# A change to a kernel

A Trainium2 kernel in Tile. Each change is traced through the code before it is run; then its result is given, and at the end why.

## The inputs

From the reference program:

~~~python
D_MODEL = 1024
BATCH = 1
SEQ = 256
DEPTH = 2
DEC_BATCH = 8
DEC_SEQ = 8
PAST_LEN = 2048
PAGE_SIZE = 128
EPS = 1e-6
POOL_WINDOWS = (2, 4, 8, 16)
POOL_GROUPS = 4
POOL_GROUP_DIM = D_MODEL // 8
POOL_WIDTH = POOL_GROUPS * POOL_GROUP_DIM
POOL_BUF = 15
MLA_HEADS = 8
QK_NOPE = 64
QK_ROPE = 32
V_HEAD = 64
Q_LORA = 384
KV_LORA = 256
MLA_WIDTH = MLA_HEADS * V_HEAD
MLA_SCALE = (QK_NOPE + QK_ROPE) ** -0.5
ROPE_THETA = 10000.0
Q_BLOCK = 128
DN_HEADS = 8
DN_DK = 64
DN_DV = 64
DN_KEY_WIDTH = DN_HEADS * DN_DK
DN_WIDTH = DN_HEADS * DN_DV
CONV_W = 4
CONV_CH = 2 * DN_KEY_WIDTH + DN_WIDTH
DN_CHUNK = 64
N_BRANCH = 3
IN_SPLITS = (POOL_WIDTH, POOL_WIDTH,
             Q_LORA, KV_LORA, QK_ROPE, MLA_WIDTH,
             CONV_CH, DN_WIDTH, DN_HEADS, DN_HEADS,
             N_BRANCH * D_MODEL)
IN_WIDTH = sum(IN_SPLITS)
kernel_name = 'hybrid_pool_mla_gdn_step'
~~~

The reference program's inputs, by name, type and shape:

~~~text
x_prompt: float32 [1, 256, 1024]
x_sample: float32 [8, 8, 1024]
cache_kv_latent: float32 [2, 160, 128, 256]
cache_k_rope: float32 [2, 160, 128, 32]
state_pool: float32 [2, 8, 15, 512]
state_conv: float32 [2, 8, 3, 1536]
state_delta: float32 [2, 8, 8, 64, 64]
page_table: int32 [8, 16]
norm_g: float32 [2, 1024]
w_in: float32 [2, 1024, 7344]
pool_mix: float32 [2, 4, 128, 128]
pool_scale: float32 [2, 512]
q_norm_g: float32 [2, 384]
w_uq: float32 [2, 384, 768]
kv_norm_g: float32 [2, 256]
w_uk: float32 [2, 256, 8, 64]
w_uv: float32 [2, 256, 8, 64]
conv_w: float32 [2, 4, 1536]
a_log: float32 [2, 8]
dt_bias: float32 [2, 8]
dn_norm_g: float32 [2, 64]
w_br_pool: float32 [2, 512, 1024]
w_br_mla: float32 [2, 512, 1024]
w_br_dn: float32 [2, 512, 1024]
w_out: float32 [2, 1024, 1024]
final_norm_g: float32 [1024]
~~~

## The kernel

This version passes the check below. Parts that the changes do not touch are left out, as marked.

~~~python
import math
from contextlib import ExitStack, contextmanager
import numpy as np
import concourse.bass as bass
import concourse.bacc as _bacc
import concourse.tile as _tile
from concourse import mybir
from concourse.bass_utils import run_bass_kernel_spmd as _run
F32 = mybir.dt.float32
F32R = mybir.dt.float32r
I32 = mybir.dt.int32
AF = mybir.ActivationFunctionType
ALU = mybir.AluOpType
AX = mybir.AxisListType
PSUM = bass.MemoryType.PSUM
DM, TP, TS, T = 1024, 256, 64, 320
NB, NS, NPAGE, PAGE = 8, 8, 16, 128
EPS = 1e-6
SCALE = 96 ** -0.5
NEG = -1e30
WINDOWS = (2, 4, 8, 16)
C_POOL, C_ZPOOL, C_Q, C_KV, C_KR, C_ZMLA = 0, 512, 1024, 1408, 1664, 1696
C_QKV, C_ZDN, C_BETA, C_ALPHA, C_GATE = 2208, 3744, 4256, 4264, 4272
WRAW = 4
RQ = 1
FT, FU, FN = 3, 1, 2
KVB = 8
WSP = 2
THB = 2
NG = 12
ORD0 = (4, 5)
# ... lines 32 to 39 stand in the diff
        full = np.zeros((128, a.shape[1]), np.float32)
        full[: a.shape[0]] = a
        at[name] = (sum(c.shape[1] for c in cols), a.shape[1])
        cols.append(full)
    p = np.arange(128)
    eye = np.eye(128, dtype=np.float32)
    add("ident", eye)
    add("bones", (p[:, None] // 64 == p[None, :] // 64).astype(np.float32))
    add("ones", np.ones((128, 128), np.float32))
    add("sel2", eye[:, :64] + eye[:, 64:])
    diag = np.where(p[None, :] <= p[:, None], 0.0, NEG).astype(np.float32)
    add("causal", np.concatenate([diag, np.zeros((128, 128), np.float32), diag], axis=1))
    s = p % 8
    win = np.full((128, 112), NEG, np.float32)
    for half in range(2):
        r = slice(64 * half, 64 * half + 64)
        win[r, 48 + 8 * half : 56 + 8 * half] = np.where(np.arange(8)[None, :] <= s[r, None], 0.0, NEG)
    add("win", win)
    add("bm", (np.arange(128)[:, None] % 64 // 8 == np.arange(8)[None, :]).astype(np.float32))
    add("okv", np.stack([p % 8 * 4 + a for a in range(4)], axis=1).astype(np.float32))
    add("okr", (p % 8).astype(np.float32)[:, None])
    j, i = p[:, None] % 64, np.arange(64)[None, :]
# ... lines 62 to 86 left out
    pos = np.concatenate([np.arange(TP), np.tile(2048 + np.arange(NS), NB)]).astype(np.float32)
# ... lines 88 to 94 left out
CONST, CAT = _constants()
C_P1, C_ROPE = CAT["rst"][0], CAT["cos"][0]
def trunk(tc, I, O, layers=2):
    nc = tc.nc
    ctx = ExitStack()
    mult, add, sub, amax, amin = ALU.mult, ALU.add, ALU.subtract, ALU.max, ALU.min
    pool = lambda name, **k: ctx.enter_context(tc.tile_pool(name=name, bufs=1, **k))
    per = pool("per")
    banks, wcfg = {}, {}
    @contextmanager
    def phase(name, psum, side="left"):
        with tc.tile_pool(name=name, bufs=1, side=side, reuse_waits="tile") as sb, tc.tile_pool(name=name + "_ps", bufs=1, space=PSUM, reuse_waits="tile") as pp:
# ... lines 107 to 117 left out
    def enter(*a, **k):
        st = ExitStack()
        return st, st.enter_context(phase(*a, **k))
    cst = per.tile([128, C_P1], F32, name="cst")
    parts = [cst, None, None]
    nc.scalar.dma_start(cst[:, :384], I["consts"][:, :384])
    def c(n):
        k, w = CAT[n]
        i = (k >= C_P1) + (k >= C_ROPE)
        k -= (0, C_P1, C_ROPE)[i]
        return parts[i][:, k : k + w]
    ident, ones, bones, sel2 = c("ident"), c("ones"), c("bones"), c("sel2")
    epsc = per.tile([128, 5], F32, name="epsc")
    for k, v in enumerate((EPS, math.log(0.125), math.log(0.5), 1.0, 0.0)):
        nc.gpsimd.memset(epsc[:, k : k + 1], v)
    eps_b, ln8_b, lnk_b, one_b, zero_b = (epsc[:, k : k + 1] for k in range(5))
    tt = nc.vector.tensor_tensor
    stt = nc.vector.scalar_tensor_tensor
    act = nc.scalar.activation
    def bc(ap, shape):
        return ap.to_broadcast(shape)
    idx, idr = [], []
    kv_src = I["cache_kv_latent"].rearrange("l n (r s) c -> (l n r) (s c)", s=4)
    kr_src = I["cache_k_rope"].rearrange("l n (r s) c -> (l n r) (s c)", s=16)
    def load_w(src, nk, n):
        raw = per.tile([128, 8, 128], F32, tag="wraw", name="wraw", bufs=WRAW)
# ... lines 144 to 150 stand in the diff
        wl = wp.tile([128, 8, 128], F32R, tag="wl", name="wl", bufs=n)
        h, lo = wh[:, :nk, :], wl[:, :nk, :]
        if view:
            h, lo = view(h), view(lo)
# ... lines 155 to 161 stand in the diff
            i = act(h, x, AF.Copy)
            tt(lo, x, h.bitcast(F32), sub)
        else:
            i = act(h, x, AF.Copy, scale=scale)
            stt(lo, x, scale, h.bitcast(F32), mult, sub)
        return i
    def mm3(out, w, x, nk, first=0):
        wh, wl = w
        xh, xl = x
        if l == 0 and turn[0] <= WLP:
            for k in range(nk):
                nc.tensor.matmul(out, wh[:, k, :], xh[:, first + k, :], start=k == 0, stop=False)
                nc.tensor.matmul(out, wh[:, k, :], xl[:, first + k, :], start=False, stop=False)
            for k in range(nk):
                nc.tensor.matmul(out, wl[:, k, :], xh[:, first + k, :], start=False, stop=k == nk - 1)
            return
        for k in range(nk):
            nc.tensor.matmul(out, wh[:, k, :], xh[:, first + k, :], start=k == 0, stop=False)
            nc.tensor.matmul(out, wh[:, k, :], xl[:, first + k, :], start=False, stop=False)
            nc.tensor.matmul(out, wl[:, k, :], xh[:, first + k, :], start=False, stop=k == nk - 1)
    def open1(l):
        pec, ptc = ExitStack(), ExitStack()
        pe = pec.enter_context(tc.tile_pool(name=f"pe_{l}", bufs=1, side="right", reuse_waits="tile"))
        p1c, p1 = enter(f"p1_{l}", dict(zip(("pj", "A", "B", "M"), K["p1"])))
        pt = ptc.enter_context(tc.tile_pool(name=f"pt_{l}", bufs=1, reuse_waits="tile"))
        return pec, pe, p1c, p1, ptc, pt
    K = KS[0]
    opened = open1(0)
    _, _, _, p1, _, pt = opened
# ... lines 191 to 193 left out
    for _ in range(WARM):
        nc.tensor.matmul(idle[:, :256], zero[:, :128], zero, start=True, stop=True)
    xnat = []
    for t, src in enumerate((I["x_prompt"][0, :128], I["x_prompt"][0, 128:], I["x_sample"].rearrange("b s d -> (b s) d"))):
# ... lines 198 to 202 left out
    nc.scalar.dma_start(g8, I["norm_g"][0].rearrange("(k p) -> k p", p=128))
    ahead = []
    def thin(l):
        raw = per.tile([128, 8, 128], F32, tag="wraw", name="wraw", bufs=WRAW)[:, :, :72]
        nc.gpsimd.memset(raw[:, :, 40:64], 0.0)
        with nc.allow_non_contiguous_dma(reason="thin columns"):
            for col, n, at in ((C_KR, 32, 0), (C_BETA, 8, 32), (C_ALPHA, 8, 64)):
                nc.sync.dma_start(raw[:, :, at : at + n], I["w_in"][l][:, col : col + n].rearrange("(k p) n -> p k n", p=128))
        return raw
    def load_conv(l):
        old = [pt.tile([128, 2, 4, 64], F32, tag="AT", name="old", bufs=3).rearrange("p c q i -> p (c q i)") for _ in range(3)]
        conv_old = I["state_conv"][l].rearrange("b j c -> (b j) c")
# ... lines 215 to 218 left out
    for ct in ORD0[:1]:
        ahead.append(load_w(I["w_in"][0][:, conv_col(ct) : conv_col(ct) + 128], 8, 128))
    old0 = load_conv(0)
    for ct in ORD0[1:]:
        ahead.append(load_w(I["w_in"][0][:, conv_col(ct) : conv_col(ct) + 128], 8, 128))
    small0 = thin(0)
    prm, adt = [], []
    def load_prm(l, nat, qs, after=None):
        r, k = 0, 0
        def rows(src, n, c0=0, step=True):
            nonlocal r, k
            qs[k % len(qs)].dma_start(nat[r : r + n, c0 : c0 + src.shape[1]], src)
            k += 1
            r += n if step else 0
        rows(I["norm_g"][l].rearrange("(k p) -> k p", p=128), 8)
        rows(I["pool_scale"][l].rearrange("(k p) -> k p", p=128), 4)
        rows(I["q_norm_g"][l].rearrange("(k p) -> k p", p=128), 3)
        rows(I["kv_norm_g"][l].rearrange("(k p) -> k p", p=128), 2)
        rows(I["conv_w"][l].rearrange("j (k p) -> (j k) p", p=128), 48)
        rows(I["dn_norm_g"][l : l + 1, :], 1, step=False)
        rows(I["dn_norm_g"][l : l + 1, :], 1, 64)
        rows(I["final_norm_g"].rearrange("(k p) -> k p", p=128), 8)
# ... lines 241 to 248 left out
        with nc.allow_non_contiguous_dma(reason="16 scalars"):
            qs[0].dma_start(ad[64:72, 0:1], I["a_log"][l].rearrange("(h o) -> h o", o=1))
            qs[-1].dma_start(ad[64:72, 1:2], I["dt_bias"][l].rearrange("(h o) -> h o", o=1))
        with tc.issue_after(after.ins) if after else ExitStack():
# ... lines 253 to 285 left out
    b = ps("M", "g8")
# ... lines 287 to 289 left out
    xT = p1.tile([128, 8, T], F32, tag="kv5", name="xT", bufs=1)
    tags = [t for t in XT for _ in range(banks["n"][t])]
# ... lines 292 to 297 left out
    for k in range(8):
# ... lines 299 to 303 left out
        stt(xn[1][:, k, :], b[:, :T], g0[:, k : k + 1], h.bitcast(F32), mult, sub)
# ... lines 305 to 321 left out
    def rstd(pq, tiles, dim, tag):
        b = ps("M", "ss")
# ... lines 324 to 335 left out
    for l in range(layers):
        turn[0], K = 0, KS[l]
        P = prm[l]
        g_norm, g_ps, g_q, g_kv = P[:, 0:8], P[:, 8:12], P[:, 12:15], P[:, 15:17]
        g_conv, g_dn, g_fin = P[:, 17:65], P[:, 65:66], P[:, 66:74]
        pec, pe, p1c, p1, ptc, pt = opened if l == 0 else open1(l)
        hkv = pe.tile([128, 2, T], F32, name="hkv")
        chunk = {}
        def proj(col):
            w = split_w(ahead.pop(0) if ahead else load_w(I["w_in"][l][:, col : col + 128], 8, 128), 8)
            b = ps(chunk.get("tag", "pj"), "pj")
            mm3(b[:, :T], w, xn, 8)
            return b[:, :T]
        zs = [None] * 12
        def zproj(i, col):
            b = proj(col)
            z = per.tile([128, T], F32, tag="zs", name="zs", bufs=12)
            tt(z, b, rn, mult)
            t = per.tile([128, T], F32, tag="th", name="th", bufs=THB)
            act(t, z, AF.Tanh, scale=0.5)
            stt(z, t, 1.0, z, add, mult)
            zs[i] = z
# ... lines 358 to 367 stand in the diff
            tt(t, b[:, :T], rn, mult)
            act(t, t, AF.Tanh, scale=0.5)
            early[n, m] = t
        rn_s = rn[:, TP:].rearrange("p (b i) -> p b i", i=8)
        stT = pt.tile([128, 12, 24], F32, name="stT")
        b = ps(STB, "stT")
        old = old0 if l == 0 else load_conv(l)
        spn = pt.tile([128, 8, 64], F32, tag="ATm", name="spn", bufs=3).rearrange("p a b -> p (a b)")[:120]
        nc.sync.dma_start(spn, I["state_pool"][l].rearrange("b j c -> (b j) c"))
        for i in range(12):
            (pin if l == 0 else lambda i: i)(nc.tensor.transpose(b[:, i * 24 : i * 24 + 24], old[i // 4][:24, i % 4 * 128 : i % 4 * 128 + 128], ident[:24, :24]))
        nc.vector.tensor_copy(stT, b[:, :288].rearrange("p (i n) -> p i n", n=24))
        cnew = pt.tile([128, 12, 32], F32, name="cnew")
        mixw = pt.tile([128, 4, 128], F32, name="mixw")
        nc.scalar.dma_start(mixw, I["pool_mix"][l].rearrange("g c d -> c g d"))
        spT = pt.tile([128, 480], F32, name="spT")
        b = ps("A", "spT")
        for g in range(4):
            nc.tensor.transpose(b[:, g * 120 : g * 120 + 120], spn[:, g * 128 : g * 128 + 128], ident[:120, :120])
        act(spT, b[:, :480], AF.Copy)
        def conv(ct):
            b = proj(C_QKV + ct * 128)
# ... lines 390 to 416 left out
        def bt(ck, n, k):
            return bc(tok[:, ck : ck + n, 4 * k : 4 * k + 4].unsqueeze(3), [128, n, 4, 64])
        qk = [pt.tile([128, 4, T], F32, name="kk"), p1.tile([128, 4, T], F32, name="qq")]
        l2, done = {}, {}
        def unit(a, p):
# ... lines 422 to 427 left out
            b = ps("M", "l2")
            nc.tensor.matmul(b[:, :T], bones, sq, start=True, stop=True)
            act(l2[a][:, p, :], b[:, :T], AF.Copy)
        def unit_norm(a, after=None):
            with tc.issue_after(after.ins) if after else ExitStack():
# ... lines 433 to 440 left out
        nc.sync.dma_start(parts[1], I["consts"][:, C_P1:C_ROPE])
        if l == 0:
            nc.sync.dma_start(cst[:, 384:], I["consts"][:, 384:C_P1])
        w = split_w(small, 8, lambda w: w[:, :, :72])
# ... lines 445 to 448 left out
        SM = pt.tile([128, T], F32, name="SM")
# ... lines 450 to 465 left out
        gc = SM[64:72, :]
        nc.vector.tensor_tensor_scan(gc, c("rst")[64:72, :], al[64:72, :], 0.0, mult, add)
        act(SM[0:8, :], gc, AF.Exp)
        gcp = gc[:, :TP].rearrange("p (c i) -> p c i", i=64)
        gcs = gc[:, TP:].rearrange("p (c i) -> p c i", i=8)
# ... lines 471 to 474 left out
        tt(t1p, bc(gcp[:, :, 63:64], [8, 4, 64]), gcp, sub)
        tt(t1s, bc(gcs[:, :, 7:8], [8, 8, 8]), gcs, sub)
        act(SM[96:104, :], t1[64:72, :], AF.Exp)
        b = ps("M", "tok")
# ... lines 479 to 481 left out
        tok = p1.tile([128, 5, 16], F32, name="tok")
# ... lines 483 to 486 left out
        b = ps("M", "el")
        for p in range(4):
            nc.tensor.matmul(b[:, p * 12 : p * 12 + 12], c("delt")[32:40, p * 128 : p * 128 + 128], EG[32:40, :], start=True, stop=True)
        el4 = p1.tile([128, 4, 12], F32, name="el")
# ... lines 491 to 499 left out
        def pooling(g):
# ... lines 501 to 521 left out
            stt(d[:, :TP], cur[:, 15:271], 1.0 / win, U[:, 15:271], mult, sub)
            stt(d[:, TP:].rearrange("p (b i) -> p b i", i=8), cs[:, :, 15:], 1.0 / win, Us[:, :, 15:], mult, sub)
            tt(d[:, :16], cur[:, 15:31], c("invcnt")[:, 16 * g : 16 * g + 16], mult)
            tt(d[:, :16], d[:, :16], U[:, 15:31], sub)
# ... lines 526 to 537 left out
        def pool_out():
            nc.gpsimd.dma_start(O["p_pool"][l, 0], pout[49:64, :])
            nc.sync.dma_start(O["s_pool"][l][:, 0:7, :], I["state_pool"][l][:, 8:15, :])
            for bb in range(NB):
                nc.gpsimd.dma_start(O["s_pool"][l, bb, 7:15, :], pout[64 + 8 * bb : 72 + 8 * bb, :])
        def tables():
            load_prm(1, pt.tile([128, 512], F32, tag="c6", name="nat", bufs=1)[:80, :128], (nc.sync,))
            ptab = per.tile([128, NB], I32, name="ptab")
            with nc.allow_non_contiguous_dma(reason="page table, 4 KB once"):
                for t in range(8):
                    nc.sync.dma_start(ptab.rearrange("(q t) b -> q t b", t=8)[:, t, :], I["page_table"].rearrange("b q -> q b"))
            n_pool = I["cache_kv_latent"].shape[1]
            for ll in range(layers):
# ... lines 551 to 553 left out
                ix = per.tile([128, 4, NB], I32, name=f"idx{ll}")
                for a in range(4):
                    nc.vector.tensor_scalar(ix[:, a, :], ptab, 32.0, off[:, a : a + 1], mult, add)
                ir = per.tile([128, NB], I32, name=f"idr{ll}")
# ... lines 558 to 564 left out
        def late_tables():
            with tc.issue_after(done[0].ins) if TA else ExitStack():
# ... lines 567 to 569 left out
        fillers = [fillers[i] for i in K["fo"]]
        gated = [lambda p=p: zproj(8 + p, C_ZDN + 128 * p) for p in range(4)]
        gated += [lambda i=i: zproj(4 + i, C_ZMLA + 128 * i) for i in range(4)]
        for z, at in zip(gated, K["zp"]):
# ... lines 574 to 578 left out
        def fill(n=1, tag="pj"):
            chunk["tag"] = tag
            for _ in range(n):
                if fillers:
                    fillers.pop(0)()
            chunk["tag"] = "pj"
        qkT = p1.tile([128, 5, 4, 64], F32, name="qkT")
        WT = p1.tile([128, 5, 4, 64], F32, name="WT")
        ATs, TSs, Ds = [], [], []
        a8 = pt.tile([128, 20, 8], F32, name="a8")
        def products(out, a, c0, n, D):
            KK = ps("A", "KK")[:, : n * 256].rearrange("p (c q i) -> p c q i", c=n, q=4)
            for i in range(n):
                tk = slice((c0 + i) * 64, (c0 + i) * 64 + 64)
# ... lines 593 to 595 left out
        fill(K["kk"][0])
        for t, c0, n in tts:
            G = ps("B", "G")
            Gd = pt.tile([128, 2, 4, 64], F32, tag="ATm", name="Gd", bufs=3)
            for i in range(n):
                tk = slice((c0 + i) * 64, (c0 + i) * 64 + 64)
                nc.gpsimd.tensor_tensor(
                    Gd[64:72, i], c("delt")[64:72, 0:256].rearrange("p (q i) -> p q i", q=4), bc(gc[:, tk].unsqueeze(1), [8, 4, 64]), mult,
                )
            nc.tensor.matmul(G[:, : n * 256], c("delt")[64:72, 256:384], Gd[64:72, :n].rearrange("p c q i -> p (c q i)"), start=True, stop=True)
            D = qkT[:, c0 : c0 + n]
            mk = c("mask_p") if t < 2 else c("mask_s")
            for i in range(n):
                nc.gpsimd.tensor_tensor(D[:, i], bc(mk.unsqueeze(1), [128, 4, 64]), bt(c0 + i, 1, 2)[:, 0], sub)
            tt(D, D, G[:, : n * 256].rearrange("p (c q i) -> p c q i", c=n, q=4), add)
            act(D, D, AF.Exp)
            nc.gpsimd.tensor_tensor(D, D, bt(c0, n, 1), mult)
            AT = pt.tile([128, 2, 4, 64], F32, tag="AT", name="AT", bufs=3)[:, :n]
            products(AT, 0, c0, n, D)
            fill(K["kk"][t + 1])
# ... lines 616 to 618 left out
            nc.vector.tensor_reduce(a8[:, 4 * c0 : 4 * c0 + 4 * n], x.rearrange("p u (b i) -> p u i b", i=8), AX.X, add)
            ATs.append(AT.rearrange("p c q i -> p (c q) i"))
        for _ in range(K["ga"]):
            gate("pj")
# ... lines 623 to 625 left out
        tt(R[:, :, 7:], bc(c("eye8")[:, 7:].unsqueeze(1), [128, 20, 1]), a8[:, :, 7:], sub)
        for k in range(6, 0, -1):
# ... lines 628 to 631 left out
            tt(R[:, :, k:], R[:, :, k:], X[:, :, k:], sub)
        for t, c0, n in tts:
# ... lines 634 to 637 left out
            tt(TS_[:, 1].rearrange("p u (b i) -> p u b i", i=8), bc(R[:, 4 * c0 : 4 * c0 + 4 * n].unsqueeze(2), u4), bc(bd.unsqueeze(1), u4), mult)
            if t < 2:
                nc.vector.transpose(flat(TS_[:, 0]), flat(TS_[:, 1]))
        fill(K["f8"])
# ... lines 642 to 646 left out
        for m in LEVELS:
            last = m == LEVELS[-1]
            Ys = []
            for t in range(2):
                ATm = pt.tile([128, 8, 64], F32, tag="ATm", name="ATm", bufs=3)
                nc.gpsimd.tensor_tensor(ATm, ATs[t], bc(c(f"lvl{m}").unsqueeze(1), [128, 8, 64]), mult)
                Y = ps("A", "Y")[:, :256].rearrange("p (h i) -> p h i", i=32)
# ... lines 654 to 662 left out
                if m == K["un"]:
                    after8 = i
                Ys.append(Yb)
            fill(K["fy"][LEVELS.index(m)], K["ya"])
            for t in range(2):
                TS_, Yb = TSs[t], Ys[t]
                Z = ps("B", "Z")[:, :256].rearrange("p (h i) -> p h i", i=32)
                for u in range(8):
                    for er, lo, hi in zip(halves, start, second):
                        if last:
                            nc.tensor.matmul(Z[lo, u], Yb[hi, u], TS_[hi, 1, u, 32:], start=True, stop=True)
                        else:
                            nc.tensor.matmul(Z[er, u], TS_[er, 1, u], Yb[er, u], start=True, stop=True)
                if last:
                    for lo in start:
                        tt(TS_[lo, 1, :, 32:], TS_[lo, 1, :, 32:], Z[lo], sub)
                else:
                    o = first(TS_[:, 0], m)
                    tt(o, o, Z.rearrange("p u (b i) -> p u b i", i=m), sub)
                    nc.vector.transpose(flat(TS_[:, 1]), flat(TS_[:, 0]))
            fill(K["fz"][LEVELS.index(m)], K["zb"])
            for _ in range(K["gm"][LEVELS.index(m)]):
                gate(K["zb"])
        for _ in range(K["gb"]):
            gate("pj")
        unit_norm(1, after8)
        for t, c0, n in tts:
            products(qkT[:, c0 : c0 + n], 1, c0, n, Ds[t])
        kv5 = p1.tile([128, 8, T], F32, tag="kv5", name="ktv", bufs=1).rearrange("p k n -> p (k n)").rearrange("p (c a q d) -> p c a q d", c=5, a=2, q=4)
# ... lines 692 to 700 left out
        for t, c0, n in tts:
            for a in range(2):
                b = ps("A", "ktv")[:, : n * 256].rearrange("p (c q d) -> p c q d", c=n, q=4)
                for i in range(n):
                    for p, er in eight:
                        x = vT[p] if a else qk[0][:, p]
                        nc.tensor.matmul(b[er, i, p], x[er, (c0 + i) * 64 : (c0 + i) * 64 + 64], sel2[er, :], start=True, stop=True)
                if a:
                    act(kv5[:, c0 : c0 + n, 1], b, AF.Copy, scale=0.5)
                else:
                    tt(kv5[:, c0 : c0 + n, 0], b, bt(c0, n, 3), mult)
                    ke = pt.tile([128, 2, 4, 64], F32, tag="ATm", name="ke", bufs=3)[:, :n]
                    tt(ke, b, bt(c0, n, 0), mult)
            TS_ = TSs[t]
            U = ps("A", "U")[:, : n * 256].rearrange("p (c q i) -> p c q i", c=n, q=4)
            W = ps("B", "W")[:, : n * 256].rearrange("p (u i) -> p u i", i=64)
            for i in range(n):
                for p, er in eight:
                    nc.tensor.matmul(U[er, i, p], TS_[er, 1, 4 * i + p], kv5[er, c0 + i, 1, p], start=True, stop=True)
# ... lines 720 to 722 left out
            for _ in range(K["gc"][t]):
                gate("pj")
            act(kv5[:, c0 : c0 + n, 1], U, AF.Copy)
            nc.vector.tensor_copy(WT[:, c0 : c0 + n].rearrange("p c q i -> p (c q) i"), W)
        fill(len(fillers) - n_late)
        ptc.close()
        p2c = ExitStack()
        p2 = p2c.enter_context(tc.tile_pool(name=f"p2_{l}", bufs=1, side="right", reuse_waits="tile"))
# ... lines 731 to 736 left out
        qn = p2.tile([128, 4, T], F32, name="qn")
        qr = p2.tile([128, 2, T], F32, name="qr")
        krr = p2.tile([128, T], F32, name="krr")
        qlat = p2.tile([128, 2, 8, 64], F32, tag="qlat", name="qlat", bufs=1)
        q4d = tc.dram_tile([32, 8, 9, 64], F32, name=f"q4d{l}")
        so = p2.tile([128, 4, 64], F32, name="so")
        mo = p2.tile([128, 4], F32, name="mo")
        wuv = p2.tile([128, 2, 512], F32, name="wuv")
        ckt = p2.tile([128, 3, 256], F32, name="ckt")
        pqc = ExitStack()
        pq = pqc.enter_context(tc.tile_pool(name=f"pq_{l}", bufs=1, side="right", reuse_waits="tile"))
# ... lines 748 to 750 left out
        nc.sync.dma_start(parts[2], I["consts"][:, C_ROPE:])
        wuk = pq.tile([128, 2, 512], F32, name="wuk")
        nc.sync.dma_start(wuk, I["w_uk"][l].rearrange("(c p) h d -> p c (h d)", p=128))
        nc.sync.dma_start(wuv, I["w_uv"][l].rearrange("(c p) h d -> p c (h d)", p=128))
        wukT = pq.tile([128, 4, 256], F32, name="wukT")
        ckv, rqs = hkv, {}
        def transposed_wuk():
            for q in range(2):
                b = ps("B", "wukT")
# ... lines 760 to 771 left out
        def keys_out():
            krt = pq.tile([128, 3, 32], F32, name="krt")
            bk = ps("M", "krt")
            for t in range(3):
                n = 128 if t < 2 else 64
                b = ps("A", "ckt")
# ... lines 778 to 792 left out
        def uq(hh, j):
            if j == 0:
                rq = pq.tile([128, 3, 384], F32, tag="rq", name="rq", bufs=RQ)
                nc.sync.dma_start(rq, I["w_uq"][l][:, hh * 384 : hh * 384 + 384].rearrange("(k p) n -> p k n", p=128))
                rqs[hh] = rq.rearrange("p k (h n) -> p k h n", n=96)
            rh = rqs[hh]
            if j < 2:
                w = split_w(rh[:, :, 2 * j : 2 * j + 2, 0:64], 3, lambda a: a.rearrange("p k (h n) -> p k h n", h=2))
            else:
                w = split_w(rh[:, :, :, 64:96], 3, lambda a: a.rearrange("p k (h n) -> p k h n", h=4))
# ... lines 803 to 810 left out
        def latent_queries():
            for e in range(2):
                er = slice(64 * e, 64 * e + 64)
                b = ps("A", "qlat")
# ... lines 815 to 831 left out
            for j in range(4):
                sc = ps("A", "scn")
# ... lines 834 to 840 left out
        fillers += [late[i] for i in K["to"] if not 5 <= i < 13 or K["zp"][i - 5] < 0]
        pxc = ExitStack()
        px = pxc.enter_context(tc.tile_pool(name=f"px_{l}", bufs=1, reuse_waits="tile"))
        st = []
        for p in range(4):
            x = px.tile([128, 8, 64], F32, tag="st", name="st", bufs=4)
            nc.scalar.dma_start(x, I["state_delta"][l][:, 2 * p : 2 * p + 2].rearrange("b e d v -> (e d) b v"))
# ... lines 848 to 851 left out
        for ck in range(5):
# ... lines 853 to 855 left out
            if sample:
# ... lines 857 to 859 left out
                kqs = [px.tile([128, 8, 64], F32, tag="vx", name="kqs", bufs=2).rearrange("p (q b) v -> p q b v", b=2) for _ in halves]
                for e, er in enumerate(halves):
                    KQ = ps("A", "KQ")
# ... lines 863 to 873 left out
                ws = half("M", "ws")
                qs = half("A", "qs")
# ... lines 876 to 879 left out
            elif ck:
                ws = half("M", "ws")
                for p, er in eight:
                    nc.tensor.matmul(ws[er, p], WT[er, ck, p], s[er, p, :], start=True, stop=True)
                qs = half("A", "qs")
            if ck:
                tt(vn, vn, ws, sub)
            if not sample:
                up = half("M", "us")
# ... lines 889 to 899 left out
            op = half("B", "op")
            for p, er in eight:
                nc.tensor.matmul(op[er, p], qkT[er, ck, p], vn[er, p], start=True, stop=True)
            if ck:
                tt(ot[:, ck], qs, bt(ck, 1, 0)[:, 0], mult)
# ... lines 905 to 907 left out
            fill(K["ft"][ck])
            for _ in range(K["gs"][ck]):
                gate("pj")
            if ck == 3:
                nc.gpsimd.dma_start(O["p_delta"][l, 0].rearrange("(q e) d v -> (e d) q v", e=2), s)
        for p in range(4):
            up = ps("B", "up")
# ... lines 915 to 920 left out
            fill(K["fu"][p])
            nc.gpsimd.dma_start(O["s_delta"][l][:, 2 * p : 2 * p + 2].rearrange("b e d v -> (e d) b v"), st[p])
        fill(K["fn"])
# ... lines 924 to 931 left out
        for p in range(4):
            b = ps("A", "oT")
# ... lines 934 to 938 left out
        for _ in range(K["gq"]):
            gate("pj")
# ... lines 941 to 944 left out
        for p in range(4):
            b = ps("A", "kn")
# ... lines 947 to 950 left out
        pqc.close()
        pxc.close()
        p1c.close()
        kvp = p2c.enter_context(tc.tile_pool(name=f"kv_{l}", bufs=1, side="right", reuse_waits="tile"))
        olat = p2.tile([128, 2, 8, 64], F32, tag="qlat", name="olat", bufs=1)
        p2b, pb = enter(f"pb_{l}", dict(A=2, M=2, S=1), "right")
        pdc = ExitStack()
        pd = pdc.enter_context(tc.tile_pool(name=f"pd_{l}", bufs=1, reuse_waits="tile"))
        vv = pd.tile([128, 2, 512], F32, name="vv")
        for t in range(2):
            b = ps("A", "vv")
# ... lines 962 to 966 left out
        KVT = {}
        def gather(bb):
            kr = kvp.tile([128, 512], F32, tag="kr", name="kr", bufs=3)
            at = lambda i: bass.IndirectOffsetOnAxis(ap=i, axis=0)
            if bb % 3 == 2:
                kvs = [per.tile([128, 8, 128], F32, tag="wraw", name="wraw", bufs=WRAW).rearrange("p k n -> p (k n)") for _ in range(4)]
            else:
                kvs = [kvp.tile([128, 1024], F32, tag="kv", name="kv", bufs=KVB) for _ in range(4)]
            for a in (0, 2, 1, 3):
                nc.gpsimd.indirect_dma_start(out=kvs[a], out_offset=None, in_=kv_src, in_offset=at(idx[l][:, a, bb : bb + 1]))
                if a == 0:
                    nc.gpsimd.indirect_dma_start(out=kr, out_offset=None, in_=kr_src, in_offset=at(idr[l][:, bb : bb + 1]))
            KVT[bb] = kvs, kr
        def turned(bb):
            kvs, kr = KVT[bb]
            KT = pd.tile([128, 8, 512], F32, tag="KT", name="KT", bufs=1)
            krT = pd.tile([128, 512], F32, tag="krT", name="krT", bufs=1)
            nc.vector.transpose(krT, kr)
            v = KT.rearrange("p k (a i r) -> p a i k r", a=4, i=4)
            for a in (0, 2, 1, 3):
                nc.vector.transpose(v[:, a], kvs[a].rearrange("p (i k c) -> p i k c", i=4, k=8))
            return KT, krT
        def scores(bb):
            KT, krT = turned(bb)
            q4 = kvp.tile([128, 9, 64], F32, tag="q4", name="q4", bufs=2)
            for g in range(4):
                nc.gpsimd.dma_start(q4[32 * g : 32 * g + 32], q4d[:, bb])
            S = pb.tile([128, 1024], F32, tag="S", name="S", bufs=2)
            mx = pb.tile([128, 12], F32, tag="mx", name="mx", bufs=2)
            nc.gpsimd.memset(mx, 0.0)
            nc.gpsimd.memset(mx[:, 2:3], NEG)
# ... lines 998 to 1010 stand in the diff
                accum_out=mx[:, 1:2],
            )
            tt(mx[:, 3:4], mx[:, 1:2], mx[:, 2:3], amax)
            swap(mx, 3)
            nc.vector.tensor_scalar(mx[:, 4:5], mx[:, 3:4], mx[:, 11:12], -1.0, amax, mult)
            act(S[:, :1024], S[:, :1024], AF.Exp, bias=mx[:, 4:5], accum_out=mx[:, 5:6])
            act(so[own, j], so[own, j], AF.Exp, bias=mx[own, 4:5], accum_out=mx[own, 6:7])
            return S, mx
        def attend(bb, S, mx):
            kvs, _ = KVT[bb]
            PT = pb.tile([128, 1024], F32, tag="PT", name="PT", bufs=1)
            PTn = pb.tile([64, 64], F32, tag="PTn", name="PTn", bufs=2)
            for q in range(2):
                b = ps("M", "PT")
                for i in range(4):
                    o = (4 * q + i) * 128
                    nc.tensor.transpose(b[:, i * 128 : i * 128 + 128], S[:, o : o + 128], ident)
                act(PT[:, q * 512 : q * 512 + 512], b, AF.Copy)
            b = ps("M", "PTn")
            own = halves[bb % 2]
            nc.tensor.transpose(b[:64, :64], so[own, bb // 2], ident[own, own])
            nc.vector.tensor_copy(PTn, b[:64, :64])
            pv = ps("A", "pv")
            for gg in range(2):
                for i in range(4):
                    for hf in range(2):
                        n = 4 * gg + i
                        nc.tensor.matmul(
                            pv[64 * hf : 64 * hf + 64, :256], PT[:, n * 128 + 64 * hf : n * 128 + 64 * hf + 64],
                            kvs[2 * hf + gg][:, i * 256 : i * 256 + 256], start=n == 0, stop=hf != bb % 2 and n == 7,
                        )
            nc.tensor.matmul(pv[own, :256], PTn, ckt[:64, 2, :], start=False, stop=True)
            o = pb.tile([128, 256], F32, tag="o", name="o", bufs=2)
            act(o, pv[:, :256], AF.Copy, scale=mx[:, 10:11])
            return o
        def swap(mx, k):
            for er, other in (halves, halves[::-1]):
                nc.vector.tensor_copy(mx[er, 11:12], mx[other, k : k + 1])
        def weigh(mx):
            tt(mx[:, 9:10], mx[:, 5:6], mx[:, 6:7], add)
            swap(mx, 9)
            tt(mx[:, 10:11], mx[:, 9:10], mx[:, 11:12], add)
            nc.vector.reciprocal(mx[:, 10:11], mx[:, 10:11])
        def combine(bb, o):
            b = ps("M", "olat")
            for cc in range(2):
                nc.tensor.matmul(b[:, cc * 64 : cc * 64 + 64], o[:, cc * 128 : cc * 128 + 128], sel2, start=True, stop=True)
            nc.vector.tensor_copy(
                olat.rearrange("p c h (b s) -> p c h b s", b=8)[:, :, :, bb, :],
                b[:, :128].rearrange("p (c h s) -> p c h s", c=2, h=8),
            )
        def prompt_scores(h):
            p, er = eight[h]
            e, rr = h % 2, slice(32 * (h % 4), 32 * (h % 4) + 32)
            nc.gpsimd.tensor_copy(qx[e][er], qn[er, p, :TP])
            nc.gpsimd.tensor_copy(qx[e][rot[e]], qr[rr, h // 4, :TP])
            kr = slice(0, 128 if e else 96)
            sc = ps("A", "psc")
            for qb in range(2):
                o = sc[:, qb * 128 : 128 + qb * 256]
                nk = 128 + qb * 128
                tq = slice(qb * 128, qb * 128 + 128)
                nc.tensor.matmul(o, qx[e][kr, tq], kn[e][kr, p, :nk], start=True, stop=True)
            S = pd.tile([128, 384], F32, tag="pS", name="pS", bufs=2)
            stt(S, sc[:, :384], SCALE, c("causal"), mult, add)
            st2 = pd.tile([128, 6], F32, tag="st2", name="st2", bufs=2)
            nc.vector.tensor_reduce(st2[:, 0:1], S[:, :128], AX.X, amax, negate=True)
            nc.vector.tensor_reduce(st2[:, 1:2], S[:, 128:], AX.X, amax, negate=True)
            act(S[:, :128], S[:, :128], AF.Exp, bias=st2[:, 0:1], accum_out=st2[:, 2:3])
            act(S[:, 128:], S[:, 128:], AF.Exp, bias=st2[:, 1:2], accum_out=st2[:, 3:4])
            nc.vector.reciprocal(st2[:, 4:6], st2[:, 2:4])
            nc.gpsimd.tensor_scalar(S[:, :128], S[:, :128], st2[:, 4:5], None, mult)
            nc.gpsimd.tensor_scalar(S[:, 128:], S[:, 128:], st2[:, 5:6], None, mult)
            return S
        def prompt_attend(h, S):
            p, er = eight[h]
            b = ps("M", "pT")
            for i in range(3):
                nc.tensor.transpose(b[:, i * 128 : i * 128 + 128], S[:, i * 128 : i * 128 + 128], ident)
            PT = pd.tile([128, 384], F32, tag="pPT", name="pPT", bufs=1)
            act(PT, b[:, :384], AF.Copy)
            vh = slice(h * 64, h * 64 + 64)
            po = ps("M", "po")
            nc.tensor.matmul(po[er, :TP], vv[:, 0, vh], PT[:, :256], start=True, stop=False)
            nc.tensor.matmul(po[er, 128:TP], vv[:, 1, vh], PT[:, 256:], start=False, stop=True)
            stt(zs[4 + p][er, :TP], po[er, :TP], 0.5, zs[4 + p][er, :TP], mult, mult)
        gather(0)
        gather(1)
        gather(2)
        accs = {}
        def split_y(pool, y0):
            yb[y0] = (pool.tile([128, 4, T], F32R, name=f"yH{y0}"), pool.tile([128, 4, T], F32R, name=f"yL{y0}"))
            for i in range(4):
                split_x(yb[y0][0][:, i, :], yb[y0][1][:, i, :], zs[y0 + i])
        def branch(n, m, tag):
            if (n, m) not in early:
                gate("pj")
            t = early[n, m]
            _, wname, y0 = branches[n]
            w = split_w(load_w(I[wname][l][:, m * 128 : m * 128 + 128], 4, 128)[:, :4, :], 4)
            b = ps(tag, "br")
            mm3(b[:, :T], w, yb[y0], 4)
            if n == 0:
                accs[m] = p3a.tile([128, T], F32, tag="acc", name="acc", bufs=4)
                stt(accs[m], t, 1.0, b[:, :T], add, mult)
            else:
# ... lines 1117 to 1145 stand in the diff
            gate(K["bt"][2])
        branch(0, 0, K["bt"][3])
        combine(*before)
        for _ in range(K["ge"][2]):
            gate(K["bt"][2])
        branch(0, 1, K["bt"][4])
        b = ps("A", "oml")
        for p in range(4):
            for e in range(2):
                h = 2 * p + e
                for cc in range(2):
                    nc.tensor.matmul(b[64 * e : 64 * e + 64, p * 64 : p * 64 + 64], wuv[:, cc, h * 64 : h * 64 + 64], olat[:, cc, h, :], start=cc == 0, stop=cc == 1)
        for p in range(4):
            stt(zs[4 + p][:, TP:], b[:, p * 64 : p * 64 + 64], 0.5, zs[4 + p][:, TP:], mult, mult)
        p2b.close()
        p2c.close()
        pec.close()
        last = l == layers - 1
        p3c, p3 = enter(f"p3_{l}", dict(pj=2, A=6) if last else dict(pj=4, A=4))
        wcfg.update(pool=p3, n=2)
        split_y(p3, 8)
        split_y(p3, 4)
# ... lines 1168 to 1170 left out
        for mp in range(4):
            for n in range(3):
                for m in (2 * mp, 2 * mp + 1):
                    if n or m > 1:
                        branch(n, m, "A")
# ... lines 1176 to 1178 left out
        if last:
            y6 = [ps("A", "yo") for _ in range(6)]
            t0s = (0, 128, 192)
        for mp in range(4):
            for i in range(2):
                m = 2 * mp + i
                w = split_w(load_w(I["w_out"][l][:, m * 128 : m * 128 + 128], 8, 128), 8)
# ... lines 1186 to 1218 left out
        p3c.close()
        p3e.close()
    ctx.close()
_INS = ["x_prompt", "x_sample", "cache_kv_latent", "cache_k_rope", "state_pool", "state_conv", "state_delta", "page_table",
        "norm_g", "w_in", "pool_mix", "pool_scale", "q_norm_g", "w_uq", "kv_norm_g", "w_uk", "w_uv", "conv_w", "a_log",
# ... lines 1224 to 1229 left out
def kernel(**inputs):
    nc = _bacc.Bacc("TRN2", target_bir_lowering=False, num_devices=1)
    arrays, I, O = {}, {}, {}
    for name in _INS:
        a = np.ascontiguousarray(inputs[name])
        arrays[f"in_{name}"] = a
        I[name] = nc.dram_tensor(f"in_{name}", a.shape, mybir.dt.from_np(a.dtype), kind="ExternalInput").ap()
    arrays["in_consts"] = CONST
    I["consts"] = nc.dram_tensor("in_consts", CONST.shape, F32, kind="ExternalInput").ap()
    for name, shape in _OUTS:
        O[name] = nc.dram_tensor(f"out_{name}", shape, F32, kind="ExternalOutput").ap()
    with _tile.TileContext(nc, schedule_with_timeline_sim=True) as tc:
        trunk(tc, I, O)
    r = _run(nc, [arrays], core_ids=[0])
    return tuple(r.results[0][f"out_{name}"] for name, _ in _OUTS)
~~~

## The check

Each version is built for the chip and then run in the instruction-level simulator with its race detector on. The run must end, and the outputs must be finite and agree with the reference within bounds. A version can fail by a data race, a semaphore race, a deadlock, NaN or inf, wrong values, a read of memory that it has not written, or a refusal by the build. The simulator fills memory that was never written with NaN and refuses most reads of bytes that still belong to an earlier tile. Tile gives a tile its slot at its first write; tiles of one tag take their slots in the order in which the code first writes them, while other ready work may be reordered; a deadlock over slots is found when the kernel is built. The race detector takes semaphore waits and drains, with what follows from them, as order. Queue order serves between TensorE's matmuls and transposes, except in the row-tile case below; on another engine it does not order a compute instruction's write after an earlier compute instruction's read, whatever the distance. It also counts as data races, when nothing orders them, two engines on one PSUM bank and 32-partition quadrant, reads included; two matmuls from different row tiles of one tiling mode into one bank and quadrant; and two Pool instructions in which different Q7 cores both read or both write the same 16 partitions, the cores being counted from each operand's start partition. A wait on an engine's compute instruction covers its earlier compute instructions. Most reads of SBUF or PSUM bytes last written under another tensor's name are refused, padding included.

## Change 1, to the kernel above

~~~diff
--- before.py
+++ after.py
@@ -32,8 +32,9 @@
 PRM, RNB, STB, XT, WLP = "M", "M", "M", ("A", "B"), 2
 WARM, WN, TA = 8, 6, 1
 XK, XL, XD = 2, 2, (0, 2, 4)
-KS = [{'kk': [1, 1, 2, 3], 'ga': 3, 'gm': [0, 2, 0], 'un': 16, 'gb': 0, 'gc': [0, 0, 0], 'ft': [5, 2, 3, 3, 2], 'fu': [0, 1, 2, 1], 'fn': 3, 'gs': [0, 0, 2, 1, 0], 'gq': 0, 'gp': [0, 0, 0, 0, 0, 0, 0, 0], 'ge': [1, 1, 1], 'ya': 'B', 'zb': 'A', 'fy': [2, 1, 1], 'fz': [1, 1, 1], 'p1': [2, 2, 2, 2], 'p2': [2, 2, 2, 2], 'hd': [3, 0, 2, 1, 1, 1, 0, 0], 'fo': [0, 1, 2, 3, 4, 5, 6, 7, 8, 9, 12, 13, 10, 14, 11, 18, 15, 16, 17, 19], 'to': [0, 2, 6, 1, 3, 5, 7, 13, 14, 8, 15, 16, 18, 9, 17, 10, 4, 11, 12], 'bt': ['A', 'A', 'A', 'A', 'M'], 'lo': [1, 2, 4, 5, 8, 13], 'zp': [-1, -1, -1, 19, -1, -1, -1, -1], 'f8': 3}, {'kk': [1, 1, 2, 3], 'ga': 3, 'gm': [0, 0, 0], 'un': 8, 'gb': 1, 'gc': [0, 0, 0], 'ft': [5, 2, 3, 3, 1], 'fu': [0, 1, 2, 1], 'fn': 3, 'gs': [0, 0, 2, 1, 0], 'gq': 0, 'gp': [0, 0, 0, 0, 0, 0, 0, 0], 'ge': [1, 1, 2], 'ya': 'B', 'zb': 'B', 'fy': [2, 1, 2], 'fz': [1, 0, 1], 'p1': [2, 2, 3, 1], 'p2': [2, 2, 2, 2], 'hd': [3, 0, 2, 1, 1, 1, 0, 0], 'fo': [0, 1, 5, 2, 3, 4, 6, 7, 8, 9, 12, 13, 10, 14, 11, 18, 15, 16, 17, 19], 'to': [0, 2, 5, 1, 6, 3, 7, 13, 14, 8, 15, 16, 18, 9, 17, 10, 4, 11, 12], 'bt': ['A', 'A', 'A', 'M', 'M'], 'lo': [1, 2, 4, 5, 15], 'zp': [-1, -1, -1, 19, -1, -1, -1, -1], 'f8': 3}]
+KS = [{'kk': [1, 1, 2, 3], 'ga': 3, 'gm': [0, 2, 0], 'un': 16, 'gb': 0, 'gc': [0, 0, 0], 'ft': [5, 2, 3, 3, 2], 'fu': [0, 1, 2, 1], 'fn': 3, 'gs': [0, 0, 2, 1, 0], 'gq': 0, 'gp': [0, 0, 0, 0, 0, 1, 1, 0], 'ge': [1, 1, 1], 'ya': 'B', 'zb': 'A', 'fy': [2, 1, 1], 'fz': [1, 1, 1], 'p1': [2, 2, 2, 2], 'p2': [2, 2, 2, 2], 'hd': [3, 0, 2, 1, 1, 1, 0, 0], 'fo': [0, 1, 2, 3, 4, 5, 6, 7, 8, 9, 12, 13, 10, 14, 11, 18, 15, 16, 17, 19], 'to': [0, 2, 6, 1, 3, 5, 7, 13, 14, 8, 15, 16, 18, 9, 17, 10, 4, 11, 12], 'bt': ['A', 'A', 'A', 'A', 'M'], 'lo': [1, 2, 4, 5, 8, 13], 'zp': [-1, -1, -1, 19, -1, -1, -1, -1], 'f8': 3}, {'kk': [1, 1, 2, 3], 'ga': 3, 'gm': [0, 0, 0], 'un': 8, 'gb': 1, 'gc': [0, 0, 0], 'ft': [5, 2, 3, 3, 1], 'fu': [0, 1, 2, 1], 'fn': 3, 'gs': [0, 0, 2, 1, 0], 'gq': 0, 'gp': [0, 0, 0, 0, 0, 1, 1, 0], 'ge': [1, 1, 2], 'ya': 'B', 'zb': 'B', 'fy': [2, 1, 2], 'fz': [1, 0, 1], 'p1': [2, 2, 3, 1], 'p2': [2, 2, 2, 2], 'hd': [3, 0, 2, 1, 1, 1, 0, 0], 'fo': [0, 1, 5, 2, 3, 4, 6, 7, 8, 9, 12, 13, 10, 14, 11, 18, 15, 16, 17, 19], 'to': [0, 2, 5, 1, 6, 3, 7, 13, 14, 8, 15, 16, 18, 9, 17, 10, 4, 11, 12], 'bt': ['A', 'A', 'A', 'M', 'M'], 'lo': [1, 2, 4, 5, 15], 'zp': [-1, -1, -1, 19, -1, -1, -1, -1], 'f8': 3}]
 LEVELS = (8, 16, 32)
+HD = (2, 1, 1, 1, 1, 1, 1, 0)
 def _constants():
     cols, at = [], {}
     def add(name, a):
@@ -144,7 +145,7 @@
         nc.sync.dma_start(raw[:, :nk, :n], src.rearrange("(k p) n -> p k n", p=128))
         return raw
     turn, hold = [0], []
-    def split_w(raw, nk, view=None):
+    def split_w(raw, nk, view=None, spare=False):
         turn[0] += 1
         wp, n = (wcfg["pool"], wcfg["n"]) if wcfg and turn[0] % 2 else (per, WSP)
         wh = wp.tile([128, 8, 128], F32R, tag="wh", name="wh", bufs=n)
@@ -155,7 +156,7 @@
         i = hold.pop(0) if hold else None
         with tc.issue_after(i.ins) if i else ExitStack():
             act(h, raw, AF.Copy)
-        (nc.gpsimd.tensor_tensor if turn[0] in K["lo"] else tt)(lo, raw, h.bitcast(F32), sub)
+        (nc.gpsimd.tensor_tensor if spare or turn[0] in K["lo"] else tt)(lo, raw, h.bitcast(F32), sub)
         return wh, wl
     def split_x(h, lo, x, scale=None):
         if scale is None:
@@ -358,10 +359,10 @@
         branches = ((0, "w_br_pool", 0), (2, "w_br_dn", 8), (1, "w_br_mla", 4))
         order = [(n, 2 * mp + i) for mp in range(4) for n in range(3) for i in range(2)]
         early = {}
-        def gate(tag):
+        def gate(tag, spare=False):
             n, m = order.pop(0)
             c0 = C_GATE + branches[n][0] * DM + m * 128
-            w = split_w(load_w(I["w_in"][l][:, c0 : c0 + 128], 8, 128), 8)
+            w = split_w(load_w(I["w_in"][l][:, c0 : c0 + 128], 8, 128), 8, spare=spare)
             b = ps(tag, "gate")
             mm3(b[:, :T], w, xn, 8)
             t = per.tile([128, T], F32, tag="gt", name="gt", bufs=NG)
@@ -998,13 +999,13 @@
             own, j = halves[bb % 2], bb // 2
             nc.gpsimd.tensor_copy(mx[own, 2:3], mo[own, j : j + 1])
             sc = banks["pool"].tile([128, 4, 512], F32, tag="S", name="sc", bufs=1)
-            for k in (8, *range(8)):
+            for k in range(9):
                 for hf in range(2):
                     for g in range(4):
                         r, keys_ = slice(32 * g, 32 * g + 32), slice(256 * hf, 256 * hf + 256)
                         nc.tensor.matmul(
                             sc[64 * hf : 64 * hf + 64, g, :256], q4[r, k, :], krT[r, keys_] if k == 8 else KT[r, k, keys_],
-                            start=k == 8, stop=k == 7,
+                            start=k == 0, stop=k == 8,
                         )
             nc.vector.tensor_scalar(
                 S.rearrange("p (n g r) -> p g n r", n=8, g=4), sc[:, :, :256].rearrange("p g (n r) -> p g n r", n=8), SCALE, None, mult, amax,
@@ -1117,29 +1118,36 @@
                 stt(t, t, 1.0, b[:, :T], add, mult)
                 nc.gpsimd.tensor_tensor(accs[m], accs[m], t, add)
         S, mx = scores(0)
-        before = None
+        before, waiting = None, []
         heads = list(range(8))
         for bb in range(NB):
-            for _ in range(K["gp"][bb]):
-                gate(K["bt"][0])
-            new = [(h, prompt_scores(h)) for h in [heads.pop(0) for _ in range(K["hd"][bb])]]
-            nS, nmx = scores(bb + 1) if bb + 1 < NB else (None, None)
-            weigh(mx)
-            if before:
-                combine(*before)
-            for h in new:
-                prompt_attend(*h)
-            if bb == NB - 1:
-                pdc.close()
-                p3e = ExitStack()
-                p3a = p3e.enter_context(tc.tile_pool(name=f"p3a_{l}", bufs=1, reuse_waits="tile"))
-                yb = {}
-                split_y(p3a, 0)
-                for _ in range(K["ge"][0]):
-                    gate(K["bt"][1])
-            o = attend(bb, S, mx)
-            if bb + 3 < NB:
-                gather(bb + 3)
+            with tc.manual_schedule(engines={mybir.EngineType.PE}):
+                weigh(mx)
+                last_b = bb == NB - 1
+                if not last_b:
+                    nS, nmx = scores(bb + 1)
+                else:
+                    for h in waiting:
+                        prompt_attend(*h)
+                    pdc.close()
+                    p3e = ExitStack()
+                    p3a = p3e.enter_context(tc.tile_pool(name=f"p3a_{l}", bufs=1, reuse_waits="tile"))
+                    yb = {}
+                    split_y(p3a, 0)
+                    for _ in range(K["ge"][0]):
+                        gate(K["bt"][1])
+                o = attend(bb, S, mx)
+                if bb + 3 < NB:
+                    gather(bb + 3)
+                if before:
+                    combine(*before)
+                if not last_b:
+                    new = [(h, prompt_scores(h)) for h in [heads.pop(0) for _ in range(HD[bb])]]
+                    for h in waiting:
+                        prompt_attend(*h)
+                    waiting = new
+                    for _ in range(K["gp"][bb]):
+                        gate("A", True)
             before = bb, o
             S, mx = nS, nmx
         for _ in range(K["ge"][1]):
~~~

### Trace

1. The diff, in order.
- `KS`: only `gp` changes, to one gate each at bb 5 and bb 6 in both layers. This touches tags `wraw`, `wh`, `wl`, `gt` and bank tag A.
- `HD = (2, 1, 1, 1, 1, 1, 1, 0)` replaces `K["hd"]`.
- `split_w` and `gate` gain `spare`, which sends the low-part subtraction to Pool.
- `scores`: k runs 0..8 with `start=k == 0, stop=k == 8`. It touches PSUM tile `sc` (tag S, 4 banks).
- The batch loop is reordered. `prompt_attend` lags by one iteration, `combine` follows `attend`, and the body sits under `tc.manual_schedule(engines={mybir.EngineType.PE})`.

2. The accumulation flags. `sc` is `[128, 4, 512]` fp32, so each g owns one 2 KiB bank. At k=0 each pair (hf, g) starts its own group, on partitions 64hf..64hf+63 of bank g. The Trainium skill's PSUM page says a first matmul clears the written bits of the bank only on the 32-partition quadrants it writes. The start for hf=1 therefore leaves the bits of hf=0 intact. k=1..7 and then k=8 add, giving nine terms as before. Only the summation order differs, which is fp32 rounding.

3. Does a bank see two row tiles? `r = slice(32 * g, 32 * g + 32)` is the row tile and g is also the bank. Bank g receives row tile g only, and the two hf values are column positions on different quadrants. The operands for k=8 are `q4[r, 8, :]` and `krT[r, keys_]`, written by the q4 DMAs and by the transpose in `turned`. No mixed-row-tile pair arises.

4. Heads by hand. bb=0 takes heads 0,1 and attends none. bb=1 takes 2 and attends 0,1. bb=2 takes 3 and attends 2. A middle trip, bb=4, takes 5 and attends 4. bb=6 takes 7 and attends 6. bb=7 attends 7 before `pdc.close()`. The counts 2+6 sum to 8, so every head is attended exactly once, while `pd`, `vv` and `pS` are open.

5. Tag `pS` has `bufs=2`. At bb=1, S of head 2 is a third tile while heads 0 and 1 both wait. Can the fixed PE order lock here? PE issues the `psc` matmuls for head 2 and then the transposes of head 0. The `stt` for head 2 waits for the slot of head 0, which those transposes release. They need S of head 0, whose writers are finished or independent, and an M bank. They do not need the `stt` of head 2. DVE is outside the manual set, so its later ready work can go ahead. The A bank held by `psc` is freed after the transposes, and `prompt_attend` asks only for M banks. There is no cycle. From bb=2 on, only two tiles are live.

6. `pPT` has `bufs=1`: heads 0 and 1 are attended one after the other. The `act` of head 1 waits for the `po` matmuls of head 0, which are earlier on PE. M has 2 banks: `pT` is freed by the `act`, `po` by the `stt` on `zs`. Neither waits for later PE work.

7. The decode pipeline. `scores(bb+1)` writes S and `mx` with `bufs=2`, taking the slots of bb-1. Their last readers are in `attend(bb-1)`, in the previous iteration. The `sc` tile (`bufs=1`) is freed by the scaling `tensor_scalar`, which needs those S and `mx` slots. `KT` and `krT` are freed by the score matmuls of the previous batch. That holds for bb=0, 3 and 6 alike.

8. Tag `o`, `bufs=2`. `attend(bb)` writes o(bb) before `combine(bb-1)`. Live are o(bb-1) and o(bb), since o(bb-2) was combined in iteration bb-1. At bb=2, o(0) was combined at bb=1. The `combine` after the loop handles bb=7, so all eight columns of `olat` are written before the `oml` matmuls.

9. Gathers. gather(3) comes after `attend(0)` and takes its kv slots. gather(4) follows attend(1), gather(6) attend(3), gather(7) attend(4). Each is used by `scores` two iterations later. `kr` has 3 slots, and kr(0) is released by `turned(0)`.

10. The new gates and `wraw`, 4 slots. gather(2) and gather(5) each fill all four. gather(5) is issued at bb=2, after attend(2), and held until attend(5). Would a gate need a slot during that hold? The first new gate is at bb=5, below `o = attend(bb, S, mx)`, so the PE reads that free the slots precede it. At bb=6 no gather holds `wraw`, since gather(8) is excluded by `if bb + 3 < NB`. The gate in bb=7 is likewise clear.

11. Tag `gt`, `NG = 12`. Layer 0: ga 3, gm 2, gs 3 give 8; gp makes 10; `ge[0]` 11; `ge[1]` 12. `branch(0, 0)` then consumes one before `ge[2]` asks for the thirteenth. Layer 1: 3+1+3 = 7, then 9, 10, 11, one consumed, then `ge[2]` adds two and reaches 12. The limit is touched but not exceeded. `order` pops the pairs in the order in which `branch` consumes them, so later gates find consumed slots.

12. Bank A, 2 banks, for `gate("A", True)`. The gate's bank is released by `tt(t, b[:, :T], rn, mult)`, whose `gt` slot is free by step 11. The next demands are `pv` or `psc`, behind it on PE. `wh`/`wl` are freed by `mm3`.

13. `spare` on Pool: `lo`, `raw` and `h` are SBUF tiles. The same call form with the F32R output already runs for turns in `K["lo"]`, so it is legal for an engine without PSUM. `xn` and `rn` have the same readers in this phase through the `ge[0]` gate.

14. The Python names. `nS, nmx` at bb=7 keep the bb=6 values and go unused after the loop. `waiting` and `before` are initialised. `p3e`, `p3a` and `yb` are set at bb=7, before their later uses. `weigh(mx)` reads columns 5 and 6, written in `scores(bb)`. Its column 11 write follows the earlier read in `scores`, an order Tile tracks. The definition of `manual_schedule` is not visible; the Trainium skill does not say how it acts on pools opened inside it.

15. No definite fault was found. The riskiest new access is the third `pS` tile at bb=1 under fixed PE order, closed by the head 0 transposes, which do not depend on it. Next comes `gt` at exactly 12, closed by `branch(0, 0)` standing before `ge[2]`. The remaining risk is a builder rule or slot cycle in unseen lines. The forecast is a pass.

Verdict before the run: it passes the check (chance of passing: 82 in 100).

### Result

The version passed the check.

## Why change 1 passed

A near version deadlocked:

~~~text
DeadlockException: Deadlock detected!
Tile wraw_3908 (needed by I-3909, InstDMACopy from kernel.py::145) is waiting for a slot of tag 'wraw' (without tag= or offset=, a tile's tag is its name) of pool 'per' (bufs=4); all of that tag's slots are held by wraw_3400, wraw_3401, wraw_3402, wraw_3403.
Tile mx_4154 (needed by I-4155, InstMemset from kernel.py::997) is waiting for a slot of tag 'mx' (without tag= or offset=, a tile's tag is its name) of pool 'pb_0' (bufs=2); all of that tag's slots are held by mx_3728, mx_3963.
[cut]
~~~

From that version to this one:

~~~diff
--- before.py
+++ after.py
@@ -33,5 +33,5 @@
 WARM, WN, TA = 8, 6, 1
 XK, XL, XD = 2, 2, (0, 2, 4)
-KS = [{'kk': [1, 1, 2, 3], 'ga': 3, 'gm': [0, 2, 0], 'un': 16, 'gb': 0, 'gc': [0, 0, 0], 'ft': [5, 2, 3, 3, 2], 'fu': [0, 1, 2, 1], 'fn': 3, 'gs': [0, 0, 2, 1, 0], 'gq': 0, 'gp': [0, 1, 0, 1, 0, 1, 0, 0], 'ge': [1, 1, 1], 'ya': 'B', 'zb': 'A', 'fy': [2, 1, 1], 'fz': [1, 1, 1], 'p1': [2, 2, 2, 2], 'p2': [2, 2, 2, 2], 'hd': [3, 0, 2, 1, 1, 1, 0, 0], 'fo': [0, 1, 2, 3, 4, 5, 6, 7, 8, 9, 12, 13, 10, 14, 11, 18, 15, 16, 17, 19], 'to': [0, 2, 6, 1, 3, 5, 7, 13, 14, 8, 15, 16, 18, 9, 17, 10, 4, 11, 12], 'bt': ['A', 'A', 'A', 'A', 'M'], 'lo': [1, 2, 4, 5, 8, 13], 'zp': [-1, -1, -1, 19, -1, -1, -1, -1], 'f8': 3}, {'kk': [1, 1, 2, 3], 'ga': 3, 'gm': [0, 0, 0], 'un': 8, 'gb': 1, 'gc': [0, 0, 0], 'ft': [5, 2, 3, 3, 1], 'fu': [0, 1, 2, 1], 'fn': 3, 'gs': [0, 0, 2, 1, 0], 'gq': 0, 'gp': [0, 1, 0, 1, 0, 1, 0, 0], 'ge': [1, 1, 2], 'ya': 'B', 'zb': 'B', 'fy': [2, 1, 2], 'fz': [1, 0, 1], 'p1': [2, 2, 3, 1], 'p2': [2, 2, 2, 2], 'hd': [3, 0, 2, 1, 1, 1, 0, 0], 'fo': [0, 1, 5, 2, 3, 4, 6, 7, 8, 9, 12, 13, 10, 14, 11, 18, 15, 16, 17, 19], 'to': [0, 2, 5, 1, 6, 3, 7, 13, 14, 8, 15, 16, 18, 9, 17, 10, 4, 11, 12], 'bt': ['A', 'A', 'A', 'M', 'M'], 'lo': [1, 2, 4, 5, 15], 'zp': [-1, -1, -1, 19, -1, -1, -1, -1], 'f8': 3}]
+KS = [{'kk': [1, 1, 2, 3], 'ga': 3, 'gm': [0, 2, 0], 'un': 16, 'gb': 0, 'gc': [0, 0, 0], 'ft': [5, 2, 3, 3, 2], 'fu': [0, 1, 2, 1], 'fn': 3, 'gs': [0, 0, 2, 1, 0], 'gq': 0, 'gp': [0, 0, 0, 0, 0, 1, 1, 0], 'ge': [1, 1, 1], 'ya': 'B', 'zb': 'A', 'fy': [2, 1, 1], 'fz': [1, 1, 1], 'p1': [2, 2, 2, 2], 'p2': [2, 2, 2, 2], 'hd': [3, 0, 2, 1, 1, 1, 0, 0], 'fo': [0, 1, 2, 3, 4, 5, 6, 7, 8, 9, 12, 13, 10, 14, 11, 18, 15, 16, 17, 19], 'to': [0, 2, 6, 1, 3, 5, 7, 13, 14, 8, 15, 16, 18, 9, 17, 10, 4, 11, 12], 'bt': ['A', 'A', 'A', 'A', 'M'], 'lo': [1, 2, 4, 5, 8, 13], 'zp': [-1, -1, -1, 19, -1, -1, -1, -1], 'f8': 3}, {'kk': [1, 1, 2, 3], 'ga': 3, 'gm': [0, 0, 0], 'un': 8, 'gb': 1, 'gc': [0, 0, 0], 'ft': [5, 2, 3, 3, 1], 'fu': [0, 1, 2, 1], 'fn': 3, 'gs': [0, 0, 2, 1, 0], 'gq': 0, 'gp': [0, 0, 0, 0, 0, 1, 1, 0], 'ge': [1, 1, 2], 'ya': 'B', 'zb': 'B', 'fy': [2, 1, 2], 'fz': [1, 0, 1], 'p1': [2, 2, 3, 1], 'p2': [2, 2, 2, 2], 'hd': [3, 0, 2, 1, 1, 1, 0, 0], 'fo': [0, 1, 5, 2, 3, 4, 6, 7, 8, 9, 12, 13, 10, 14, 11, 18, 15, 16, 17, 19], 'to': [0, 2, 5, 1, 6, 3, 7, 13, 14, 8, 15, 16, 18, 9, 17, 10, 4, 11, 12], 'bt': ['A', 'A', 'A', 'M', 'M'], 'lo': [1, 2, 4, 5, 15], 'zp': [-1, -1, -1, 19, -1, -1, -1, -1], 'f8': 3}]
 LEVELS = (8, 16, 32)
 HD = (2, 1, 1, 1, 1, 1, 1, 0)
~~~

The place most likely to break is tag `wraw`, `WRAW = 4`, shared by the weight loads and the page gathers. When `bb % 3 == 2`, `gather` takes all four slots and keeps them until the `pv` matmuls of `attend(bb)` have read them. `gather(2)` holds them from before the loop until `attend(2)`; `gather(5)` holds them from bb=2 until `attend(5)`. Under `tc.manual_schedule(engines={mybir.EngineType.PE})` a gate's matmuls keep their written place among the PE work of their own iteration.

The near version has `'gp': [0, 1, 0, 1, 0, 1, 0, 0]`. Its gate at bb=1 needs `wraw_3908` while `wraw_3400` to `wraw_3403`, likely those of `gather(2)`, are held. Their release lies in `attend(2)`, whose `pv` takes the next tile of bank tag A after that gate's; tiles of one tag are first written in code order, so the cycle closes. `mx_4154`, likely of `scores(4)`, then waits for `mx_3728`, likely batch 2, whose last reader is also in `attend(2)`. The gate at bb=3 would meet the same hold by `gather(5)`; not run by itself.

This version's `'gp': [0, 0, 0, 0, 0, 1, 1, 0]` puts both gates after `o = attend(bb, S, mx)` of bb=5 and bb=6. By then `attend(5)` has passed, and `if bb + 3 < NB` allows no `gather(8)`. The rule comes from the code together with the message.

On a chip. No chip run of this version is shown, and a pass in the simulator leaves that open.

The trace in hindsight. Step 10 decided it: it follows the two holds on `wraw`, by `gather(2)` and `gather(5)`, and places both new gates behind `attend(5)`. One detail of step 12 is false, without effect on the verdict: after the gate of bb=6 the next demand for a bank of tag A is neither `pv` nor `psc` but the `ge[0]` gate of bb=7 (`K["bt"][1]` is `'A'` in both layers), which also stands behind it on PE. Recounted: heads 2 + 6 = 8; `gt` reaches 12 in both layers on the printed gate calls, and step 11 assumes that no left-out line calls `gate`. Step 15 ranks `pS` and `gt` as the riskiest and leaves out `wraw`, which the near run shows to be the tight one. The pass settles the doubt in step 14 about pools opened inside `manual_schedule`, and the `pS`, bank and `gt` questions for the build and the simulator.

To carry over. When work that takes a slot of a shared tag is moved inside a fixed PE order, list for each position who holds that tag's slots, and check that the PE reads which release them stand earlier in that order than the PE work that needs the new slot.
